# Two-layer transformer forward: delta-rule mixing, sparse attention, squared-ReLU MLPs

A Trainium2 kernel in Tile, and a series of changes to it. Each change is traced through the code, then its result is given.

The kernel is written as generators whose steps `Order` interleaves: a step yields an engine, a PSUM bank, a flag or a token, and then issues its instructions. Weights arrive as units of up to 1024 columns. All but those of `compress` are split into F32R parts `hi` and `lo`, and are multiplied as `hi` by both activation parts plus `lo` by the high part. Eight PSUM banks are handed out by `yield BANK` and returned by `release`. Flags and token counts fix the order in which dependent steps are issued, and Tile adds the semaphores for the data dependences between engines. `layer0`, `mlp` and `layer1` each add their result into `X`, and a `Norm` object starts on each block of `X` as it becomes ready.

## The inputs

The reference program's inputs, by name, type and shape:

~~~text
x: float32 [1, 256, 1024]
mix_norm: float32 [2, 1024]
mlp_norm: float32 [2, 1024]
w_up: float32 [2, 1024, 4096]
w_down: float32 [2, 4096, 1024]
final_norm: float32 [1024]
ev_w_in: float32 [1, 1024, 3600]
ev_qkv_conv: float32 [1, 4, 1536]
ev_a_log: float32 [1, 8]
ev_dt_bias: float32 [1, 8]
ev_o_norm: float32 [1, 64]
ev_sc_conv: float32 [1, 3, 512]
ev_w_out: float32 [1, 1024, 1024]
od_w_in: float32 [1, 1024, 2608]
od_cmp_pos: float32 [1, 32, 64]
od_cmp_k_w1: float32 [1, 2048, 256]
od_cmp_k_w2: float32 [1, 256, 64]
od_cmp_v_w1: float32 [1, 2048, 256]
od_cmp_v_w2: float32 [1, 256, 64]
od_w_out: float32 [1, 1024, 1024]
~~~

## The kernel

This version passes the check below. Parts that the changes do not touch are left out, as marked.

~~~python
from contextlib import ExitStack
import numpy as np
import concourse.bass as bass
import concourse.bacc as bacc
import concourse.tile as tile
from concourse import mybir
from concourse.bass_utils import run_bass_kernel_spmd
F32 = mybir.dt.float32
F32R = mybir.dt.float32r
BF16 = mybir.dt.bfloat16
I32 = mybir.dt.int32
AF = mybir.ActivationFunctionType
OP = mybir.AluOpType
AX = mybir.AxisListType
PSUM = bass.MemoryType.PSUM
D = 1024
T = 256
KT = D // 128
FF = 4096
NEG = -1e30
EPS = 1e-6
CH = 4096
UN = 1024
XBIAS, DBIAS, XB0 = 300, -400, 1e9
GM, GT, GO = 2, 1, 1
HEAD, CL = 0, 0
STORE, GST = (0, 2, 4, 6, 8), (2,)
FIRST, XS = (1,) * 8, ((1, 2), (2, 4), (4, 6), (6, 8))
PK, PW, PR, F1, GZ, ZP, LD, RT, P2 = 1, 0, 1, 1, 1, 1, 1, 21, 8
KPOOL, VPOOL, QPOOL, CVB = (), (), (0, 1, 2, 3), {'conv': 4, 'pool': 2}
TAP = {'V': 290}
CHAIN, EARLY, TOK_FIRST = 0, 16, False
BYDMA, DLAT = (), 4500
YIELD = (0.0, 0.0, 0.0)
TICK, BUSY = 10240 / 3, 1500.0
MAIN, SPLIT, SHARE, LIMIT, FLOOR, CAP, SPARE = 9, 0.5, 0.5, 300, -1500.0, 4000.0, 1
ORDER1 = ('kk', 'q0', 'kc', 'vg', 'cmp', 'q1', 'wo')
def _fm(w, ko):
    a = w.reshape(KT, 128, 4, 128)
    a = a.transpose(1, 0, 2, 3) if ko else a.transpose(1, 2, 0, 3)
    return a.reshape(128, CH)
def _plan():
    w = UN, (1,) * 4
    l1 = []
    for k in ORDER1:
        l1 += {'vg': [(560, (1,) * 8)], 'cmp': [(0, (UN,) * 8)], 'wo': [w, w]}.get(k, [w])
    return [(UN // 2, FIRST), (528, (1,) * 8)] + [w] * 7 + [w] * 16 + l1 + [w] * 16
def _layout(i):
    ev = i['ev_w_in'][0]
    od = i['od_w_in'][0]
    chunks = []
    seg = lambda w, a, b: w[:, a:b]
    tok = lambda w: w.reshape(KT, 128, -1).transpose(1, 0, 2).reshape(128, -1)
    first = [_fm(seg(ev, 512, 1024), not TOK_FIRST)]
    first.append(tok(np.concatenate([seg(ev, 1536, 1792), seg(ev, 2048, 2056),
                                      seg(ev, 1792, 2048), seg(ev, 2056, 2064)], axis=1)))
    chunks.extend(first[::-1] if TOK_FIRST else first)
    for c in (1024, 0, 2576, 3088, 2064):
        chunks.append(_fm(seg(ev, c, c + 512), False))
    eo = i['ev_w_out'][0].reshape(2, 4, 128, 1024)
    if HALF[0]:
        a = eo[::-1].reshape(8, 128, 2, 512).transpose(2, 1, 0, 3)
        chunks.extend(a.reshape(2, 128, CH))
    else:
        chunks.extend(eo[h].transpose(1, 0, 2).reshape(128, CH) for h in (1, 0))
    def mlp(l):
        up, dn = i['w_up'][l], i['w_down'][l]
        for c in range(8):
            chunks.append(_fm(up[:, c * 512:(c + 1) * 512], c == 0))
        d4 = dn.reshape(32, 128, 8, 128).transpose(2, 1, 0, 3)
        for m in range(8):
            chunks.append(d4[m].reshape(128, CH))
    mlp(0)
    part = {'kc': [_fm(seg(od, 1024, 1536), ORDER1[0] == 'kc')]}
    ks, vs, kw, vw = [od[:, a:a + 256] for a in (1536, 1792, 2048, 2304)]
    kk = np.stack([ks.reshape(D, 2, 128), kw.reshape(D, 2, 128)], axis=2)
    part['kk'] = [_fm(kk.reshape(D, 512), ORDER1[0] == 'kk')]
    gl = od[:, 2560:].reshape(D, 4, 4, 3).transpose(0, 3, 2, 1).reshape(D, 48)
    vg = np.concatenate([vs, gl[:, :24], vw, gl[:, 24:]], axis=1)
    part['vg'] = [np.concatenate([tok(vg[:, :280]), tok(vg[:, 280:])], axis=1) if VH else tok(vg)]
    part['cmp'] = [np.stack([i[n][0].reshape(16, 128, 256) for n in ('od_cmp_k_w1', 'od_cmp_v_w1')], axis=2)
                   .transpose(1, 0, 2, 3).reshape(128, 2 * CH)]
    q = od[:, :1024].reshape(D, 2, 2, 4, 64).transpose(0, 3, 1, 2, 4).reshape(D, 1024)
    for c in range(2):
        part[f'q{c}'] = [_fm(q[:, c * 512:(c + 1) * 512], False)]
    wo = i['od_w_out'][0].reshape(2, 2, 4, 64, 1024).transpose(2, 0, 1, 3, 4).reshape(1024, 1024)
    part['wo'] = [h.transpose(1, 0, 2).reshape(128, CH) for h in
                  (wo.reshape(8, 128, 2, 512).transpose(2, 0, 1, 3) if HALF[1] else wo.reshape(2, 4, 128, 1024))]
    for k in ORDER1:
        chunks.extend(part[k])
    mlp(1)
    par = {}
    col = lambda v: v.reshape(-1, 128).T
    rep = lambda v: np.broadcast_to(v.reshape(1, -1), (128, v.size))
    par['wn'] = np.concatenate([col(v) for v in (i['mix_norm'][0], i['mlp_norm'][0], i['mix_norm'][1],
                                                 i['mlp_norm'][1], i['final_norm'])], axis=1)
    par['ident'] = np.eye(128)
    par['hsel'] = np.kron(np.eye(2), np.ones((64, 1)))
    par['taps'] = i['ev_qkv_conv'][0].reshape(4, 12, 128).transpose(2, 1, 0).reshape(128, 48)
    par['alog'] = rep(i['ev_a_log'][0])
    par['dtb'] = rep(i['ev_dt_bias'][0])
# ... lines 102 to 114 left out
    par['rc'] = np.tile(np.concatenate([cs, cs, one]), (2, 1))
    par['rs'] = np.tile(np.concatenate([-sn, sn, zero]), (2, 1))
# ... lines 117 to 140 left out
class Order:
    OUT = {None: 0.0, 'PE': 175.0, 'V': 10.0, 'A': 10.0, 'G': 10.0, 'D': 1200.0}
    IN = {'PE': 43.0, 'V': 23.0, 'A': 23.0, 'G': 68.0, 'D': 60.0}
    OVER = {'PE': 0.0, 'V': 80.0, 'A': 95.0, 'G': 40.0, 'D': 0.0}
    def __init__(self, banks):
        self.free = {k: 1500.0 for k in self.IN}
        self.port = [0.0, 0.0, 0.0]
# ... lines 148 to 152 left out
    def spawn(self, gen, prio=None):
        c = self.cur
        if prio is None:
            prio = 1 if c is None or c.prio in (MAIN, SPLIT) else c.prio
        s = Stream(gen, prio, c)
        self.streams.append(s)
        self._next(s, None)
    def flag(self, name):
        self.flags.setdefault(name, self._now())
    def _now(self):
        c = self.cur
        return max(c.hold, c.t + self.OUT[c.last])
    def release(self, bank):
        self.banks.append((self._now(), self.held.pop(id(bank))[0]))
    def give(self, name):
        self.tokens[name].append(self._now())
    def _lag(self, s, eng):
        return 0.0 if eng == s.last else self.OUT[s.last] + self.IN[eng]
# ... lines 171 to 190 left out
    def idle(self, eng, bank):
        c = self.cur
        start = max(c.hold + self.IN[eng], c.t + self._lag(c, eng))
        return start - max(self.free[eng], self.since[id(bank)] + self.IN[eng])
    def later(self, ns):
        self.cur.t += ns
        self.cur.last = None
# ... lines 198 to 247 left out
    def __init__(self, gen, prio, parent):
        self.gen, self.prio, self.want = gen, prio, None
        self.t, self.last, self.hold = (parent.t, parent.last, parent.hold) if parent else (0.0, None, 0.0)
TABLES = {AF.Exp: ('e',), AF.Ln: ('l',), AF.Silu: ('s',), AF.Tanh: ('e', 's')}
class Timed:
    def __init__(self, order, name, eng):
        self.order, self.name, self.eng = order, name, eng
# ... lines 255 to 275 left out
    def other(self, op, a, k, aps, size):
# ... lines 277 to 290 left out
        if self.name == 'G':
            if op == 'memset':
                return 90 + 0.9 * n,
            if op in ('tensor_scalar', 'tensor_copy'):
                return 145 + 1.2 * n,
            col = any(list(x.ap)[-1][0] == 0 for x in aps)
            return 180 + (1.68 if col else 2.12) * n,
        need = TABLES.get(a[2] if op == 'activation' else None)
        swap = 0.0
        if need and self.order.table not in need:
            self.order.table, swap = need[0], 1283.0
        return (swap + (150 if aps[1].space == PSUM else 188) + 0.85 * n + 95 * isinstance(k.get('scale'), bass.AP)
                + 190 * ('accum_out' in k)),
BANK = ('bank',)
UB, SB, SPARE1 = 4, 8, 0
SLOTS, PTS = 4, 4
WARM, KEEP, KMAX = 11, 900.0, 8
ONE, WO, HALF, SOFT, TURN, VH = 1, 0, (0, 1), None, None, 1
class Ctx:
    pass
def build(nc, tc, wts, xin, parin, out, off):
    with ExitStack() as ctx, tc.manual_schedule():
        _build(ctx, nc, tc, wts, xin, parin, out, off)
def view(bank, *shape):
    v = bank[:, :int(np.prod(shape))]
    names = "abcd"[:len(shape)]
    return v.rearrange("p (%s) -> p %s" % (" ".join(names), " ".join(names)), **dict(zip(names, shape)))
def _build(ctx, nc, tc, wts, xin, parin, out, off):
    e = Ctx()
    order = e.order = Order(8)
    V, A, PE, G = e.eng = [Timed(order, n, x) for n, x in (('V', nc.vector), ('A', nc.scalar), ('PE', nc.tensor),
# ... lines 322 to 324 left out
    pool = lambda name, bufs=1, **k: ctx.enter_context(tc.tile_pool(name=name, bufs=bufs, **k))
# ... lines 326 to 331 left out
    order.get_bank = lambda i: psum.tile([128, 512], F32, name=f"b{i}")
    npar = off['rc'][0]
    par = const.tile([128, npar], F32, name="par")
    X = e.X = const.tile([128, KT, T], F32, name="X")
    e.rtab = const.tile([128, 2, T], F32, name="rtab")
    ones = const.tile([128, 1], F32, name="ones")
    e.zeros = const.tile([128, 512], BF16, name="zeros")
    def keep(bank):
        gap = order.idle('PE', bank)
        if gap > KEEP:
            n = min(int((gap - 400) / 215), KMAX)
            for _ in range(n):
                nc.tensor.matmul(bank, e.zeros[:, :128], e.zeros, start=True, stop=True)
            at = int(order.free['PE'] / TICK)
            order.cols[at] = order.cols.get(at, 0.0) + n * 512
    e.keep = keep
    def begin():
        yield 'V'
        V.memset(ones, 1.0)
        tmp.tile([128, 72], F32, name="gap", bufs=1)
# ... lines 352 to 354 left out
        A.activation(tmp.tile([128, 1], F32, name="tb", bufs=3), ones, AF.Copy)
# ... lines 356 to 386 left out
    def loads():
# ... lines 388 to 394 left out
        for p, (pos, k) in enumerate(pieces):
# ... lines 396 to 398 left out
            if not o:
                if slot >= SB:
                    yield 'flag', f'st{slot - SB}'
                st = stage.tile([128, UN], F32, name="st")
# ... lines 403 to 405 left out
    def splits(first):
        for i in range(first, len(units), 2):
# ... lines 408 to 413 left out
            hi = unitp.tile([128, UN + 64], F32R, name=f"uh{i % UB}", tag=f"uh{i % UB}")[:, 32:32 + UN]
            lo = unitp.tile([128, UN + 64], F32R, name=f"ul{i % UB}")[:, :UN]
# ... lines 416 to 431 left out
    def split_done(i):
# ... lines 433 to 436 left out
        flag(f'u{i}')
    def unit(keep=1):
        n = taken[0]
        taken[0] += 1
        if n >= keep:
            flag(f'ud{n - keep}')
        yield 'flag', f'u{n}'
        return made[n]
# ... lines 445 to 450 left out
    P = e.P = lambda k: par[:, off[k][0]:off[k][0] + off[k][1]]
    ident = e.ident = P('ident')
    def late_consts():
        yield 'flag', 'col0'
        make = lambda nm, dt: const.tile([128, 128], dt, name=nm)
# ... lines 456 to 462 left out
        t = tmp.tile([128, T], F32, name="t", bufs=3)[:, :128]
        G.tensor_add(t, P('strict'), ident)
        G.tensor_scalar(e.ngeb, t, -1.0, -NEG, op0=OP.add, op1=OP.mult)
    def mm512(acc, hi, lo, x, first, last):
        rhs = x.rearrange("p a t -> p (a t)")
        if first:
            PE.matmul(acc, hi, rhs, start=True, stop=False)
            PE.matmul(acc[:, :T], lo, x[:, 0], start=False, stop=last)
        else:
            PE.matmul(acc[:, :T], lo, x[:, 0], start=False, stop=False)
            PE.matmul(acc, hi, rhs, start=False, stop=last)
    def mm256(acc, hi, lo, xh, xl, first, last):
        PE.matmul(acc, hi, xh, start=first, stop=False)
        PE.matmul(acc, hi, xl, start=False, stop=False)
        PE.matmul(acc, lo, xh, start=False, stop=last)
    e.mm512, e.mm256 = mm512, mm256
    def banks(n):
        r = []
        for _ in range(n):
            b = yield BANK
            r.append(b)
        return r
    e.banks = banks
    def proj_ko(norm, evac, wide=True, prio=None, per=2):
        accs = yield from banks(4)
        def piece(k, m, u):
# ... lines 489 to 515 left out
    def proj_m(x, n, evac, wide=False):
        for m in range(n):
            hi, lo = yield from unit()
            acc = yield BANK
            for k in range(KT):
                if k % GM == 0:
                    yield 'PE'
                s = slice(k * 128, k * 128 + 128)
                if wide:
                    mm512(acc, hi[:, s], lo[:, s], x[:, k], k == 0, k == KT - 1)
                else:
                    mm256(acc[:, :T], hi[:, s], lo[:, s], x[:, k, 0], x[:, k, 1], k == 0, k == KT - 1)
            spawn(evac(m, acc))
    def proj_tok(norm, half, finish, prio=None):
        accs = yield from banks(4)
        for k in range(KT):
            hi, lo = yield from unit()
            yield 'flag', f'n{norm.idx}x{k}'
            for t in range(2):
                xt = norm.x[:, k, :, t * 128:t * 128 + 128]
                for b in range(2):
                    if b % GT == 0:
                        yield 'PE'
                    s = slice(b * half, b * half + half)
                    mm256(accs[2 * t + b][:, :half], xt[:, 0], xt[:, 1], hi[:, s], lo[:, s], k == 0, k == KT - 1)
        spawn(finish(accs), prio)
    def proj_tok2(norm, half, finish):
        for b in range(2):
            accs = yield from banks(2)
            for k in range(KT):
                if k % 2 == 0:
                    hi, lo = yield from unit()
                yield 'flag', f'n{norm.idx}x{k}'
                s = slice(k % 2 * half, k % 2 * half + half)
                for t in range(2):
                    yield 'PE'
                    xt = norm.x[:, k, :, t * 128:t * 128 + 128]
                    mm256(accs[t][:, :half], xt[:, 0], xt[:, 1], hi[:, s], lo[:, s], k == 0, k == KT - 1)
            spawn(finish(accs, b))
    e.proj_tok2 = proj_tok2
    def proj_out(x, ready, nxt):
        accs = yield from banks(4)
        for k in range(KT - 2):
            yield from ready(k)
            hi, lo = yield from unit()
            for m in range(8):
                if m % GO == 0:
                    yield 'PE'
                s = slice(m * 128, m * 128 + 128)
                mm256(view(accs[m // 2], 2, T)[:, m % 2], hi[:, s], lo[:, s], *x(k), k == 0 and m % 2 == 0, False)
        us = []
        for k in (KT - 2, KT - 1):
            yield from ready(k)
            u = yield from unit(1 + len(us))
            us.append(u)
        def evac(m, acc):
            yield 'V'
            V.tensor_add(X[:, m - 1:m + 1], X[:, m - 1:m + 1], view(acc, 2, T))
            release(acc)
            spawn(nxt.ready(m - 1))
            spawn(nxt.ready(m))
        for m in range(8):
            for k in (KT - 2, KT - 1):
                yield 'PE'
                hi, lo = us[k - KT + 2]
                s = slice(m * 128, m * 128 + 128)
                mm256(view(accs[m // 2], 2, T)[:, m % 2], hi[:, s], lo[:, s], *x(k), False, k == KT - 1 and m % 2 == 1)
            if m % 2:
                spawn(evac(m, accs[m // 2]))
        e.unit_done(2)
    def proj_half(x, ready, nxt):
        def evac(m, acc):
            yield 'V'
# ... lines 589 to 617 left out
    def addab(acc, dst):
        yield 'A'
        tb = tmp.tile([128, T], F32, name="tb", bufs=3)
# ... lines 621 to 629 left out
    def rsqrt(dst, v, n):
        t = tmp.tile([128, 16], F32, name="rqt", bufs=3)[:, :n]
# ... lines 632 to 640 left out
    class Norm:
        def __init__(self, idx, last=False):
            self.idx, self.last = idx, last
            self.w = par[:, off['wn'][0] + 8 * idx:off['wn'][0] + 8 * idx + 8]
            self.x = self.acc = None
            self.begun = self.count = self.sums = 0
        def ready(self, m):
            w = self.w[:, m:m + 1]
            if self.acc is None:
                self.acc = tmp.tile([128, T], F32, name="nacc", bufs=1)
                if not self.last:
                    x = actp.tile([128, KT * 2 * T + 64], F32R, name="x")[:, 16:16 + KT * 2 * T]
                    self.x = x.rearrange("p (k a t) -> p k a t", k=KT, a=2)
            if not self.last:
                pick = yield dict(A=400, V=261 + (XBIAS if self.idx else XB0))
                if pick == 'A':
                    A.activation(self.x[:, m, 0], X[:, m], AF.Copy, scale=w)
                else:
                    V.tensor_scalar(self.x[:, m, 0], X[:, m], w, None, op0=OP.mult)
                yield 'V'
                V.scalar_tensor_tensor(self.x[:, m, 1], X[:, m], w, self.x[:, m, 0].bitcast(F32),
                                       op0=OP.mult, op1=OP.subtract)
                flag(f'n{self.idx}x{m}')
            self.begun += 1
            first = self.begun == 1
            if not first:
                yield 'take', 'sq', 3
            yield 'A'
            self.count += 1
            last = self.count == KT
            sq = self.acc if first else tmp.tile([128, T], F32, name="sq", bufs=3)
            A.activation(sq, X[:, m], AF.Square)
            if first:
                flag(f'n{self.idx}first')
            else:
                yield 'flag', f'n{self.idx}first'
                if last:
                    yield 'flag', f'n{self.idx}sum'
                    spawn(self.finish(sq), 0)
                else:
                    pick = yield dict(V=334) if not self.idx else dict(G=687)
                    (V if pick == 'V' else G).tensor_add(self.acc, self.acc, sq)
                    order.give('sq')
                    self.sums += 1
                    if self.sums == KT - 2:
                        flag(f'n{self.idx}sum')
            if self.last:
                yield 'G'
                G.tensor_mul(X[:, m], X[:, m], w.to_broadcast([128, T]))
                flag(f'xw{m}')
        def finish(self, sq):
            if not self.last:
                yield 'V'
                V.tensor_add(self.acc, self.acc, sq)
                order.give('sq')
            parts = [self.acc, sq] if self.last else [self.acc]
            yield 'flag', 'par2'
            ss = yield BANK
            yield 'PE'
            if self.last:
                keep(ss)
            for i, x in enumerate(parts):
                for t in range(2):
                    PE.matmul(ss[:, t:t + 1], x[:, t * 128:t * 128 + 128], ones, start=(t == 0 and i == 0),
                              stop=(t == 1 and x is parts[-1]))
            yield 'V'
            ms = tmp.tile([128, 2], F32, name="ms")
            V.tensor_scalar(ms, ss[:, :2], 1.0 / D, EPS, op0=OP.mult, op1=OP.add)
            release(ss)
            self.col = const.tile([128, 2], F32, name="ncol", bufs=2)
            rsqrt(self.col, ms, 2)
            flag(f'col{self.idx}')
            rb = yield BANK
            yield 'PE'
            if self.last:
                keep(rb)
            for t in range(2):
                PE.transpose(rb[:, t * 128:t * 128 + 128], self.col[:, t:t + 1].to_broadcast([128, 128]), ident)
            if self.last:
                self.rows = rb[:, :T]
                flag('rows')
            yield 'A'
            self.rbc = const.tile([128, T], F32, name="rbc", bufs=2)
            A.activation(self.rbc, rb[:, :T], AF.Copy)
            if not self.last:
                release(rb)
            flag(f'norm{self.idx}')
    def main():
        n0 = Norm(0)
# ... lines 730 to 762 left out
def mlp(e, n, nxt):
    tc, tmp, X, order = e.tc, e.tmp, e.X, e.order
    V, A, PE, G = e.eng
    with tc.tile_pool(name="up", bufs=1) as up:
        U = up.tile([128, 32, 2, T], F32R, name="U")
        def evac(base):
            def f(m, acc):
                yield 'take', 'mlp', 3
                yield 'A'
                t = tmp.tile([128, T], F32, name="t", bufs=3)
                A.activation(t, acc[:, :T], AF.Relu)
                order.release(acc)
                u = up.tile([128, T], F32, name="u", bufs=3)
                A.activation(u, t, AF.Square)
                A.activation(U[:, base + m, 0], u, AF.Copy)
                yield 'V'
                V.tensor_sub(U[:, base + m, 1], u, U[:, base + m, 0].bitcast(F32))
                order.flag(f'U{n.idx}.{base + m}')
                order.give('mlp')
            return f
        yield from e.proj_ko(n, evac(0), wide=False)
        yield from e.proj_m(n.x, 28, evac(4))
        r2 = tmp.tile([128, T], F32, name="r2", bufs=1)
        def square():
            yield 'flag', f'norm{n.idx}'
            yield 'V'
            V.tensor_mul(r2, n.rbc, n.rbc)
            order.flag(f'r2.{n.idx}')
        order.spawn(square())
        def down(m, acc):
            yield 'flag', f'r2.{n.idx}'
            yield 'take', 'mlp', 3
            t = tmp.tile([128, T], F32, name="t", bufs=3)
            yield 'V'
            V.tensor_mul(t, acc[:, :T], r2)
            order.release(acc)
            V.tensor_add(X[:, m], X[:, m], t)
            order.give('mlp')
            order.spawn(nxt.ready(m))
        for m in range(KT):
            acc = yield BANK
            for k in range(32):
                if k % 8 == 0:
                    hi, lo = yield from e.unit()
                if m == 0:
                    yield 'flag', f'U{n.idx}.{k}'
                yield 'PE'
                s = slice(k % 8 * 128, k % 8 * 128 + 128)
                e.mm256(acc[:, :T], hi[:, s], lo[:, s], U[:, k, 0], U[:, k, 1], k == 0, k == 31)
            order.spawn(down(m, acc))
def layer0(e, n, nxt):
    nc, tc, tmp, X, P, ident, order = e.nc, e.tc, e.tmp, e.X, e.P, e.ident, e.order
    V, A, PE, G = e.eng
    rsqrt, hilo, banks = e.rsqrt, e.hilo, e.banks
    spawn, flag, release, give = order.spawn, order.flag, order.release, order.give
    with ExitStack() as ctx:
        p1 = ctx.enter_context(tc.tile_pool(name="g1", bufs=1))
        p2 = ctx.enter_context(tc.tile_pool(name="g2", bufs=2))
        m4 = ctx.enter_context(tc.tile_pool(name="m4", bufs=1))
        big = lambda nm, tag=None: p1.tile([128, 8, 64], F32, name=nm, tag=tag or nm)
        small = lambda nm, *sh: p1.tile([128, *sh], F32, name=nm)
        taps = P('taps').rearrange("p (m j) -> p m j", j=4)
        strict, triu = P('strict'), P('triu')
        K, Q = small("K", 4, T), small("Q", 4, T)
        KB = p1.tile([128, 4, T], F32, name="KB", tag="kb")
        Vf = p1.tile([128, 4, T], F32, name="Vf", tag="vf")
        AL = [small(f"al{c}", 8, 128) for c in range(2)]
# ... lines 830 to 836 left out
        pads = {k: [p1.tile([128, 4 + T], F32, name=f"pre{k}{i}") for i in range(2)] for k in ('conv', 'pool')}
        def padded(kind):
            pads[kind].append(pads[kind].pop(0))
            return pads[kind][-1]
        def clear():
# ... lines 842 to 844 left out
            for u in U64:
                G.memset(u, 0.0)
        def zab(accs):
            yield 'flag', 'col0'
            for t in range(2):
# ... lines 850 to 913 left out
        def spans(c, q, ngk):
# ... lines 915 to 922 left out
            for j in range(4):
                yield 'A'
                if E[c] is None:
                    E[c] = m4.tile([128, 8, 128], F32, name=f"E{c}")
# ... lines 927 to 932 left out
        def pool_conv(dst, pre, w, width):
# ... lines 934 to 936 left out
            for j in range(width - 1):
                yield 'G'
                t = p2.tile([128, T], F32, name="tap")
# ... lines 940 to 942 left out
        def conv_evac(m0, dst, done, pool=(), twice=False):
            left = [4]
            def evac(m, acc):
# ... lines 946 to 953 left out
                c = p2.tile([128, T], F32, name="cv" + kind, bufs=CVB[kind])
# ... lines 955 to 983 left out
        def norms(src, r, eps):
            b = yield BANK
            ssq = view(b, 2, 8)
            for j in range(4):
                yield 'A'
                sq = p2.tile([128, T], F32, name="lsq")
# ... lines 990 to 995 left out
            s2 = tmp.tile([128, 16], F32, name="s2", bufs=1)
# ... lines 997 to 1038 left out
        def invert(c):
# ... lines 1040 to 1042 left out
            tt = p1.tile([128, 8, 32], F32, name=f"tt{c}")
            lc = p1.tile([128, 8, 32], F32, name=f"lc{c}", tag=f"lz{c}")
            uc = p1.tile([128, 8, 32], F32, name=f"uc{c}")
            ys = p1.tile([128, 8, 32], F32, name=f"ys{c}")
# ... lines 1047 to 1107 left out
        S = small("S", 4, 64)
# ... lines 1109 to 1199 left out
        def output(c):
# ... lines 1201 to 1230 left out
            ss = tmp.tile([128, 8], F32, name="oss")
            V.tensor_reduce(ss, sq, axis=AX.X, op=OP.add)
            V.tensor_scalar(ss, ss, 1.0 / 64, EPS, op0=OP.mult, op1=OP.add)
            rs = tmp.tile([128, 8], F32, name="ors")
# ... lines 1235 to 1241 left out
            if c == 0:
                p1.tile([128, 40], F32, name="gap1")
                ya.extend(p1.tile([128, 4, T], F32R, name=f"ya{a}", tag=("kb", "yl")[a]) for a in range(2))
# ... lines 1245 to 1251 left out
        def cg_evac(m, acc):
            if m == 0:
# ... lines 1254 to 1256 left out
                sc['cg'] = p1.tile([128, 4, T], F32, name="CG", tag="vf")
                sc['r2'] = tmp.tile([128, T], F32, name="r2", bufs=1)
# ... lines 1259 to 1278 left out
        def bg_evac(m, acc):
# ... lines 1280 to 1282 left out
            if not yb:
                yb.extend(m4.tile([128, 4, T], F32R, name=f"yb{a}") for a in range(2))
            yield 'V'
            t = p2.tile([128, T], F32, name="bgt", tag="lsq")
# ... lines 1287 to 1299 left out
        else:
            yield from e.proj_ko(n, conv_evac(4, K, 'k', KPOOL, True), wide=False, prio=CHAIN, per=1)
            yield from e.proj_tok(n, 264, zab, CHAIN if ZP else None)
        yield from e.proj_m(n.x, 4, conv_evac(8, Vf, 'v', VPOOL))
        yield from e.proj_m(n.x, 4, conv_evac(0, Q, 'q', QPOOL))
        yield from e.proj_m(n.x, 4, cg_evac)
        yield from e.proj_m(n.x, 4, hs_evac)
        yield from e.proj_m(n.x, 4, bg_evac)
        def ready(k):
            if k < 4:
                yield 'flag', f'yb{k}'
            else:
                yield 'flag', 'ya0'
                yield 'flag', 'ya1'
        yield from (e.proj_half if HALF[0] else e.proj_out)(lambda k: [y[:, k % 4] for y in (yb if k < 4 else ya)], ready, nxt)
def layer1(e, n, nxt):
    nc, tc, tmp, X, P, ident, order = e.nc, e.tc, e.tmp, e.X, e.P, e.ident, e.order
    V, A, PE, G = e.eng
    hilo, banks = e.hilo, e.banks
    spawn, flag, release, give = order.spawn, order.flag, order.release, order.give
    with ExitStack() as ctx:
        p1 = ctx.enter_context(tc.tile_pool(name="a1", bufs=1))
        p2 = ctx.enter_context(tc.tile_pool(name="a2", bufs=2))
        small = lambda nm, *sh: p1.tile([128, *sh], F32, name=nm)
        KC = p1.tile([128, 2, 4, 128], F32, name="kc", tag="px1_4")
        rtab, rope = e.rtab, small("rope", 2, T)
        rs8, hcol = small("rs8", 2), small("hcol", 2)
        swap = [(i + 8) % 16 if i < 16 else i for i in range(32)]
        KD = p1.tile([128, 2, 2, 2, T], F32R, name="KD")
        KL = p1.tile([128, 2, 2, 2, T], F32R, name="KL")
        VT, gate = small("VT", 2, 2, 256), small("gate", 2, 48)
        gates = gate.rearrange("p t (b i g) -> p t b i g", b=3, i=4)
        KCB = small("KCB", 2, 2, 16)
        VCB = [small(f"VCB{p}", 128) for p in range(2)]
        VCB2 = [[p1.tile([128, 128], F32R, name=f"vcb{p}{a}") for a in range(2)] if CL else VCB[p] for p in range(2)]
        hv = small("hv", 2, 4, 32)
        ohl = [None] * 4
        pcs = [small(f"pc{b}", 2, 4, 32) for b in range(2)]
        cneg = P('cneg').rearrange("p (t n) -> p t n", t=2)
        valid = P('valid').rearrange("p (t n) -> p t n", t=2)
        def clear():
            yield 'G'
            for t in (*VCB, *pcs, KCB, hv):
                G.memset(t, 0.0)
            flag('cleared')
            for s in range(2):
                yield 'G'
                G.memset(KL[64 - 64 * s:128 - 64 * s, s].bitcast(F32), 0.0)
            flag('KL')
        def scales():
            yield 'flag', 'norm2'
            yield 'V'
            for t, f in ((rs8, 0.125), (hcol, 0.5)):
                V.tensor_scalar(t, n.col, f, None, op0=OP.mult)
            flag('scales')
            yield 'G'
            G.tensor_mul(rope, rtab, n.rbc[:, None, :].to_broadcast([128, 2, T]))
            flag('rope')
            yield 'V'
            V.tensor_scalar(rtab, rope, 0.125, None, op0=OP.mult)
            flag('ropeq')
        def copy(dst, src, eng):
            n = int(np.prod(src.shape[1:]))
            ps = src.space == PSUM
            pick = yield dict(A=(52 if ps else 95) + 0.83 * n, V=68 + (1.04 if ps else 0.52) * n) if PK else eng
            if pick == 'A':
                A.activation(dst, src, AF.Copy)
            else:
                V.tensor_copy(dst, src)
# ... lines 1369 to 1381 left out
        p1.tile([128, 16], F32, name="gap1")
        blk = [p1.tile([128, 16, 64], F32, name=f"blk{i}", tag=f"ohl{i}") for i in range(2)]
# ... lines 1384 to 1394 left out
        def ks_evac(m, acc):
# ... lines 1396 to 1398 left out
            t = p2.tile([128, T], F32, name="kst", tag="pts", bufs=PTS)
# ... lines 1400 to 1402 left out
            sw = p2.tile([128, T], F32, name="sw", tag="pts", bufs=PTS)
# ... lines 1404 to 1408 left out
            V.tensor_add(t, t, sw)
            own = [slice(64 * s, 64 * s + 64) for s in range(2)]
            for s in range(2):
                yield from copy(KD[own[s], s, m // 2, m % 2], t[own[s]], 'A')
            for s in range(2):
                yield from copy(KD[own[1 - s], s, m // 2, m % 2], t[own[s]], 'V')
            yield 'V'
            for s in range(2):
                V.tensor_sub(KL[own[s], s, m // 2, m % 2], t[own[s]], KD[own[s], s, m // 2, m % 2].bitcast(F32))
            give('ks')
            flag(f'ks{m}')
        def v_part(a, t, b):
            yield 'A'
            A.activation(gate[:, t, 24 * b:24 * b + 24], a[:, 256:280], AF.Tanh, scale=hcol[:, t:t + 1])
            A.activation(VT[:, t, b], a[:, :256], AF.Copy, scale=n.col[:, t:t + 1])
            release(a)
        def v_done():
            yield 'V'
            V.tensor_scalar(gate, gate, 0.5, 0.5, op0=OP.mult, op1=OP.add)
            flag('VT')
        def v_evac(accs):
            yield 'flag', 'scales'
            for t in range(2):
                for b in range(2):
                    yield from v_part(accs[2 * t + b], t, b)
            yield from v_done()
        def v_half(accs, b):
            yield 'flag', 'scales'
            if b:
                yield 'flag', 'v0'
            for t in range(2):
                yield from v_part(accs[t], t, b)
            flag(f'v{b}')
            if b:
                yield from v_done()
        def compress():
            for i in range(2):
                yield 'flag', f'blocks{i}'
            hb = yield BANK
            for k in range(16):
                if k % 2 == 0:
                    w, done = yield from e.whole()
                yield 'PE'
                for i in range(2):
                    o = k % 2 * 512 + i * 256
                    PE.matmul(hb[64 * i:64 * i + 64, :256], blk[i][:, k], w[:, o:o + 256], start=(k == 0),
                              stop=(k == 15))
                if k % 2:
                    flag(done)
            spawn(compressed(hb))
        def compressed(hb):
            yield 'flag', 'cleared'
            yield 'A'
            hid = p1.tile([128, 256], F32, name="hid")
# ... lines 1463 to 1472 left out
            hk = p1.tile([128, 2, 4, 16], F32, name="hk")
# ... lines 1474 to 1506 left out
        def attend(i, p, QQ, use):
# ... lines 1508 to 1512 left out
            r = p2.tile([128, T], F32, name="qrot")
            sw = p2.tile([128, T], F32, name="swq")
# ... lines 1515 to 1521 left out
            V.tensor_add(r, r, sw)
            yield 'take', 'qr', 3
            qr = p2.tile([128, 2, T], F32R, name="qr", bufs=3)
            own = [slice(64 * s, 64 * s + 64) for s in range(2)]
            for s in range(2):
                yield from copy(qr[own[s], s], r[own[s]], 'A')
            yield 'V'
            for s in range(2):
                V.tensor_sub(qr[own[1 - s], s], r[own[s]], qr[own[s], s].bitcast(F32))
            give('rope')
            nm, den = (p2.tile([128, 2, 2, 2], F32, name=k, bufs=SLOTS) for k in ("nm", "den"))
            PX = [p1.tile([128, 2, 2, 128 * (t + 1)], F32, name=f"px{t}_{u % SLOTS}") for t in range(2)]
            yield 'flag', 'KL'
            for b in range(2):
                yield 'flag', f'ks{2 * p + b}'
            for t in range(2):
                n = 128 * (t + 1)
                one = ONE and not t
                if one:
                    b = yield BANK
                    bk, sc = [b, b], [view(b, 2, 2, n)[:, s] for s in range(2)]
                else:
                    bk = yield from banks(2)
                    sc = [view(b, 2, n) for b in bk]
                q = slice(t * 128, t * 128 + 128)
                yield 'PE'
                e.keep(bk[0])
                for s in range(2):
                    PE.matmul(sc[s], qr[:, s, q], KD[:, s, p, :, :n], start=not (one and s), stop=False)
                yield 'PE'
                for s in range(2):
                    PE.matmul(sc[s], qr[:, s, q], KL[:, s, p, :, :n], start=False, stop=False)
                yield 'PE'
                for s in range(2):
                    PE.matmul(sc[s][:, :, n - 128:], e.identb, e.ngeb[:, None, :].to_broadcast([128, 2, 128]),
                              start=False, stop=not one or s == 1)
                    if not one:
                        spawn(soften(u, s, t, bk[s], sc[s], PX, nm, den), SOFT)
                if one:
                    spawn(soften2(u, bk[0], PX, nm, den))
            give('qr')
            spawn(weigh(i, p, PX, den))
            spawn(combine(i, p, PX))
        def soften(u, s, t, bank, sc, PX, nm, den):
            yield 'V'
            V.tensor_reduce(nm[:, t, s], sc, axis=AX.X, op=OP.max, negate=True)
            for b in range(2):
                yield 'A'
                A.activation(PX[t][:, s, b], sc[:, b], AF.Exp, bias=nm[:, t, s, b:b + 1],
                             accum_out=den[:, t, s, b:b + 1])
            release(bank)
            flag(f'px{u}.{s}{t}')
        def soften2(u, bank, PX, nm, den):
            sc = view(bank, 2, 2, 128)
            yield 'V'
            V.tensor_reduce(nm[:, 0], sc, axis=AX.X, op=OP.max, negate=True)
            for s in range(2):
                for b in range(2):
                    yield 'A'
                    A.activation(PX[0][:, s, b], sc[:, s, b], AF.Exp, bias=nm[:, 0, s, b:b + 1],
                                 accum_out=den[:, 0, s, b:b + 1])
                flag(f'px{u}.{s}0')
            release(bank)
        def weigh(i, p, PX, den):
            u = 2 * i + p
            for t in range(2):
# ... lines 1588 to 1606 left out
        def compare(i, QQ, use):
# ... lines 1608 to 1618 left out
            sm = p2.tile([128, 2, 4, 15], F32, name="sm")
# ... lines 1620 to 1623 left out
            cm = p2.tile([128, 2, 4], F32, name="cm")
# ... lines 1625 to 1645 left out
            if CL:
                pct = p2.tile([128, 2, 2, 128], F32R, name="pct", bufs=2)
                yield from hilo(pct[:, 0], pct[:, 1], pt)
            else:
                yield 'A'
                pct = p2.tile([128, 2, 128], F32, name="pct", bufs=3)
# ... lines 1652 to 1656 left out
        def combine(i, p, PX):
# ... lines 1658 to 1660 left out
            O = ob[:, :T]
            turns, spreads = [4], [2]
            for b in range(2):
                yield 'flag', f'pw{u}.{b}'
                tss = [None, None]
                for s in range(2):
                    spawn(turn(u, b, s, PX, tss, turns), TURN)
                spawn(spread(i, p, b, tss, O, spreads))
            yield 'flag', f'pv{u}'
            yield 'flag', 'cmp1'
# ... lines 1671 to 1673 left out
            if CL:
                x = pct.rearrange("p a t q -> p a (t q)")
                e.mm256(O, *VCB2[p], x[:, 0], x[:, 1], False, True)
            else:
                PE.matmul(O, VCB2[p], pct.rearrange("p t q -> p (t q)"), start=False, stop=True)
            left[0] -= 1
            if not left[0]:
                give('pct')
            if ohl[i] is None:
                ohl[i] = p1.tile([128, 2, 2, T], F32R, name=f"ohl{i}", tag=f"ohl{i}")
            yield from hilo(ohl[i][:, 0, p], ohl[i][:, 1, p], O)
            release(ob)
            flag(f'o{u}')
        def turn(u, b, s, PX, tss, left):
            tb = yield BANK
            tp = tb[:, :384]
            yield 'take', 'pts', PTS
            yield 'PE'
            e.keep(tb)
            PE.transpose(tp[:, :128], PX[0][:, s, b], ident)
            PE.transpose(tp[:, 128:256], PX[1][:, s, b, :128], ident)
            PE.transpose(tp[:, 256:], PX[1][:, s, b, 128:], ident)
            left[0] -= 1
            if not left[0]:
                give(f'slot{u % SLOTS}')
            ts = p2.tile([128, 384], F32, name="pts", tag="pts", bufs=PTS)
            yield from copy(ts, tp, 'V' if s else 'A')
            release(tb)
            tss[s] = ts
            flag(f'ts{u}.{b}{s}')
        def spread(i, p, b, tss, O, left):
            for s in range(2):
                yield 'flag', f'ts{2 * i + p}.{b}{s}'
            yield 'PE'
            for s in range(2):
                g = 2 * p + s
                PE.matmul(O[64 * s:64 * s + 64], VT[:, 0, b, g * 64:g * 64 + 64], tss[s][:, :256],
                          start=left[0] == 2, stop=False)
            for s in range(2):
                g = 2 * p + s
                PE.matmul(O[64 * s:64 * s + 64, 128:], VT[:, 1, b, g * 64:g * 64 + 64], tss[s][:, 256:],
                          start=False, stop=False)
                give('pts')
            left[0] -= 1
            if not left[0]:
                flag(f'pv{2 * i + p}')
        cur = {}
        def q_evac(base):
            def f(m, acc):
                i, p = divmod(base + m, 2)
                if p == 0:
                    yield 'take', 'QQ', 3
                    cur[i] = p2.tile([128, 2, T], F32, name="QQ", bufs=3), [3], [2]
                    flag(f'QQ{i}')
                yield 'flag', f'QQ{i}'
                QQ, uses, left = cur[i]
                def use():
                    uses[0] -= 1
                    if not uses[0]:
                        give('QQ')
                yield from copy(QQ[:, p], acc[:, :T], 'V' if p else 'A')
                release(acc)
                spawn(attend(i, p, QQ, use), 1 + 0.1 * (2 * i + p))
                left[0] -= 1
                if not left[0]:
                    spawn(compare(i, QQ, use), 1 + 0.2 * i)
            return f
        spawn(clear())
        spawn(scales())
        for k in ORDER1:
            if k in ('kc', 'kk'):
# ... lines 1745 to 1747 left out
                else:
                    yield from e.proj_m(n.x, 4, evac, wide=wide)
            elif k == 'vg':
                yield from (e.proj_tok2(n, 280, v_half) if VH else e.proj_tok(n, 280, v_evac))
            elif k == 'cmp':
                yield from compress()
            elif k in ('q0', 'q1'):
                yield from e.proj_m(n.x, 4, q_evac(4 * int(k[1])))
        def ready(k):
            yield 'flag', f'o{k}'
        yield 'flag', f'o{WO}'
        yield from (e.proj_half if HALF[1] else e.proj_out)(lambda k: [ohl[k // 2][:, a, k % 2] for a in range(2)], ready, nxt)
def kernel(**inputs):
    i = {k: np.asarray(v) for k, v in inputs.items()}
    wts, xt, par, off = _layout(i)
    nc = bacc.Bacc("TRN2", target_bir_lowering=False, num_devices=1)
    arrays, aps = {}, []
    for name, a in (("wts", wts), ("xt", xt), ("par", par)):
        arrays[name] = a
        aps.append(nc.dram_tensor(name, a.shape, mybir.dt.from_np(a.dtype), kind="ExternalInput").ap())
    out = nc.dram_tensor("out_0_dram", (128, KT, T), F32, kind="ExternalOutput").ap()
    with tile.TileContext(nc) as tc:
        build(nc, tc, *aps, out, off)
    r = run_bass_kernel_spmd(nc, [arrays], core_ids=[0])
    o = np.asarray(r.results[0]["out_0_dram"])
    return np.ascontiguousarray(o.transpose(2, 1, 0).reshape(1, T, D))
~~~

## The check

Each version is built for the chip and then run in the instruction-level simulator with its race detector on. The run must end, and the outputs must be finite and agree with the reference within bounds. A version can fail by a data race (a PSUM bank conflict among them), a semaphore race, a deadlock, NaN or inf, wrong values, a read of memory that it has not written, or a refusal by the build. The simulator fills memory that was never written with NaN and refuses most reads of bytes that still belong to an earlier tile. Tile gives a tile its slot at its first write; tiles of one tag take their slots in the order in which the code first writes them, while other ready work may be reordered; a deadlock over slots is found when the kernel is built.

## Change 1, to the kernel above

~~~diff
--- before.py
+++ after.py
@@ -697,8 +697,6 @@
             yield 'flag', 'par2'
             ss = yield BANK
             yield 'PE'
-            if self.last:
-                keep(ss)
             for i, x in enumerate(parts):
                 for t in range(2):
                     PE.matmul(ss[:, t:t + 1], x[:, t * 128:t * 128 + 128], ones, start=(t == 0 and i == 0),
@@ -712,8 +710,6 @@
             flag(f'col{self.idx}')
             rb = yield BANK
             yield 'PE'
-            if self.last:
-                keep(rb)
             for t in range(2):
                 PE.transpose(rb[:, t * 128:t * 128 + 128], self.col[:, t:t + 1].to_broadcast([128, 128]), ident)
             if self.last:
@@ -1311,7 +1307,7 @@
             else:
                 yield 'flag', 'ya0'
                 yield 'flag', 'ya1'
-        yield from (e.proj_half if HALF[0] else e.proj_out)(lambda k: [y[:, k % 4] for y in (yb if k < 4 else ya)], ready, nxt)
+        yield from e.proj_out(lambda k: [y[:, k % 4] for y in (yb if k < 4 else ya)], ready, nxt)
 def layer1(e, n, nxt):
     nc, tc, tmp, X, P, ident, order = e.nc, e.tc, e.tmp, e.X, e.P, e.ident, e.order
     V, A, PE, G = e.eng
~~~

The change drops the two `keep` calls that `Norm.finish` makes for the last norm and has `layer0` call `e.proj_out` directly instead of choosing by `HALF[0]`. Two things are to be checked: whether every column of `ss` and `rb` that is read is written by the matmuls and transposes left in `finish`, and whether `_layout` packs the `ev_w_out` chunks in the order `proj_out` reads.

For the last norm `parts` is `[self.acc, sq]`, so four matmuls remain on `ss`. Only the first has `start=(t == 0 and i == 0)` true. The Trainium skill's page "PSUM — Partial Sum Buffer" states that such a matmul clears the written-bits of its whole bank. The matmul for `i` = 0, `t` = 1 therefore overwrites column 1, and the two for `sq` add to columns 0 and 1. `V.tensor_scalar(ms, ss[:, :2]` reads exactly these two columns. On `rb` the two transposes write columns 0–127 and 128–255, and `A.activation(self.rbc, rb[:, :T], AF.Copy)` reads those 256. Nothing that `keep` left in either bank was an operand, and every other norm already runs both steps without `keep`.

`HALF` is `(0, 1)`, so the old expression evaluated to `e.proj_out` already. `_layout` tests the same 0 and packs `eo[1]`, then `eo[0]`, each as four row blocks of 1024 columns. `proj_out` takes one such block per `k`, using `yb` for `k` 0–3 and `ya` for 4–7. Weights and operands keep their pairing.

Verdict: it passes the check.

Result: the version passed the check.

## Change 2, to the kernel above

This one passes the check and is taken as given; some later changes start from it.

~~~diff
--- before.py
+++ after.py
@@ -77,7 +77,7 @@
     part['kk'] = [_fm(kk.reshape(D, 512), ORDER1[0] == 'kk')]
     gl = od[:, 2560:].reshape(D, 4, 4, 3).transpose(0, 3, 2, 1).reshape(D, 48)
     vg = np.concatenate([vs, gl[:, :24], vw, gl[:, 24:]], axis=1)
-    part['vg'] = [np.concatenate([tok(vg[:, :280]), tok(vg[:, 280:])], axis=1) if VH else tok(vg)]
+    part['vg'] = [tok(vg)]
     part['cmp'] = [np.stack([i[n][0].reshape(16, 128, 256) for n in ('od_cmp_k_w1', 'od_cmp_v_w1')], axis=2)
                    .transpose(1, 0, 2, 3).reshape(128, 2 * CH)]
     q = od[:, :1024].reshape(D, 2, 2, 4, 64).transpose(0, 3, 1, 2, 4).reshape(D, 1024)
@@ -305,7 +305,7 @@
 UB, SB, SPARE1 = 4, 8, 0
 SLOTS, PTS = 4, 4
 WARM, KEEP, KMAX = 11, 900.0, 8
-ONE, WO, HALF, SOFT, TURN, VH = 1, 0, (0, 1), None, None, 1
+ONE, WO, HALF, SOFT, TURN = 1, 0, (0, 0), None, None
 class Ctx:
     pass
 def build(nc, tc, wts, xin, parin, out, off):
@@ -539,20 +539,6 @@
                     s = slice(b * half, b * half + half)
                     mm256(accs[2 * t + b][:, :half], xt[:, 0], xt[:, 1], hi[:, s], lo[:, s], k == 0, k == KT - 1)
         spawn(finish(accs), prio)
-    def proj_tok2(norm, half, finish):
-        for b in range(2):
-            accs = yield from banks(2)
-            for k in range(KT):
-                if k % 2 == 0:
-                    hi, lo = yield from unit()
-                yield 'flag', f'n{norm.idx}x{k}'
-                s = slice(k % 2 * half, k % 2 * half + half)
-                for t in range(2):
-                    yield 'PE'
-                    xt = norm.x[:, k, :, t * 128:t * 128 + 128]
-                    mm256(accs[t][:, :half], xt[:, 0], xt[:, 1], hi[:, s], lo[:, s], k == 0, k == KT - 1)
-            spawn(finish(accs, b))
-    e.proj_tok2 = proj_tok2
     def proj_out(x, ready, nxt):
         accs = yield from banks(4)
         for k in range(KT - 2):
@@ -1417,30 +1403,18 @@
                 V.tensor_sub(KL[own[s], s, m // 2, m % 2], t[own[s]], KD[own[s], s, m // 2, m % 2].bitcast(F32))
             give('ks')
             flag(f'ks{m}')
-        def v_part(a, t, b):
-            yield 'A'
-            A.activation(gate[:, t, 24 * b:24 * b + 24], a[:, 256:280], AF.Tanh, scale=hcol[:, t:t + 1])
-            A.activation(VT[:, t, b], a[:, :256], AF.Copy, scale=n.col[:, t:t + 1])
-            release(a)
-        def v_done():
-            yield 'V'
-            V.tensor_scalar(gate, gate, 0.5, 0.5, op0=OP.mult, op1=OP.add)
-            flag('VT')
         def v_evac(accs):
             yield 'flag', 'scales'
             for t in range(2):
                 for b in range(2):
-                    yield from v_part(accs[2 * t + b], t, b)
-            yield from v_done()
-        def v_half(accs, b):
-            yield 'flag', 'scales'
-            if b:
-                yield 'flag', 'v0'
-            for t in range(2):
-                yield from v_part(accs[t], t, b)
-            flag(f'v{b}')
-            if b:
-                yield from v_done()
+                    yield 'A'
+                    a = accs[2 * t + b]
+                    A.activation(gate[:, t, 24 * b:24 * b + 24], a[:, 256:280], AF.Tanh, scale=hcol[:, t:t + 1])
+                    A.activation(VT[:, t, b], a[:, :256], AF.Copy, scale=n.col[:, t:t + 1])
+                    release(a)
+            yield 'V'
+            V.tensor_scalar(gate, gate, 0.5, 0.5, op0=OP.mult, op1=OP.add)
+            flag('VT')
         def compress():
             for i in range(2):
                 yield 'flag', f'blocks{i}'
@@ -1531,7 +1505,6 @@
             give('rope')
             nm, den = (p2.tile([128, 2, 2, 2], F32, name=k, bufs=SLOTS) for k in ("nm", "den"))
             PX = [p1.tile([128, 2, 2, 128 * (t + 1)], F32, name=f"px{t}_{u % SLOTS}") for t in range(2)]
-            yield 'flag', 'KL'
             for b in range(2):
                 yield 'flag', f'ks{2 * p + b}'
             for t in range(2):
@@ -1748,7 +1721,7 @@
                 else:
                     yield from e.proj_m(n.x, 4, evac, wide=wide)
             elif k == 'vg':
-                yield from (e.proj_tok2(n, 280, v_half) if VH else e.proj_tok(n, 280, v_evac))
+                yield from e.proj_tok(n, 280, v_evac)
             elif k == 'cmp':
                 yield from compress()
             elif k in ('q0', 'q1'):
~~~

## Change 3, on top of change 2

~~~diff
--- before.py
+++ after.py
@@ -305,7 +305,7 @@
 UB, SB, SPARE1 = 4, 8, 0
 SLOTS, PTS = 4, 4
 WARM, KEEP, KMAX = 11, 900.0, 8
-ONE, WO, HALF, SOFT, TURN = 1, 0, (0, 0), None, None
+ONE, WO, HALF = 1, 0, (0, 0)
 class Ctx:
     pass
 def build(nc, tc, wts, xin, parin, out, off):
@@ -1312,7 +1312,7 @@
         rs8, hcol = small("rs8", 2), small("hcol", 2)
         swap = [(i + 8) % 16 if i < 16 else i for i in range(32)]
         KD = p1.tile([128, 2, 2, 2, T], F32R, name="KD")
-        KL = p1.tile([128, 2, 2, 2, T], F32R, name="KL")
+        KL = p1.tile([128, 2, 2, T], F32R, name="KL")
         VT, gate = small("VT", 2, 2, 256), small("gate", 2, 48)
         gates = gate.rearrange("p t (b i g) -> p t b i g", b=3, i=4)
         KCB = small("KCB", 2, 2, 16)
@@ -1328,10 +1328,6 @@
             for t in (*VCB, *pcs, KCB, hv):
                 G.memset(t, 0.0)
             flag('cleared')
-            for s in range(2):
-                yield 'G'
-                G.memset(KL[64 - 64 * s:128 - 64 * s, s].bitcast(F32), 0.0)
-            flag('KL')
         def scales():
             yield 'flag', 'norm2'
             yield 'V'
@@ -1400,7 +1396,7 @@
                 yield from copy(KD[own[1 - s], s, m // 2, m % 2], t[own[s]], 'V')
             yield 'V'
             for s in range(2):
-                V.tensor_sub(KL[own[s], s, m // 2, m % 2], t[own[s]], KD[own[s], s, m // 2, m % 2].bitcast(F32))
+                V.tensor_sub(KL[own[s], m // 2, m % 2], t[own[s]], KD[own[s], s, m // 2, m % 2].bitcast(F32))
             give('ks')
             flag(f'ks{m}')
         def v_evac(accs):
@@ -1523,13 +1519,13 @@
                     PE.matmul(sc[s], qr[:, s, q], KD[:, s, p, :, :n], start=not (one and s), stop=False)
                 yield 'PE'
                 for s in range(2):
-                    PE.matmul(sc[s], qr[:, s, q], KL[:, s, p, :, :n], start=False, stop=False)
+                    PE.matmul(sc[s], qr[own[s], s, q], KL[own[s], p, :, :n], start=False, stop=False)
                 yield 'PE'
                 for s in range(2):
                     PE.matmul(sc[s][:, :, n - 128:], e.identb, e.ngeb[:, None, :].to_broadcast([128, 2, 128]),
                               start=False, stop=not one or s == 1)
                     if not one:
-                        spawn(soften(u, s, t, bk[s], sc[s], PX, nm, den), SOFT)
+                        spawn(soften(u, s, t, bk[s], sc[s], PX, nm, den))
                 if one:
                     spawn(soften2(u, bk[0], PX, nm, den))
             give('qr')
@@ -1637,7 +1633,7 @@
                 yield 'flag', f'pw{u}.{b}'
                 tss = [None, None]
                 for s in range(2):
-                    spawn(turn(u, b, s, PX, tss, turns), TURN)
+                    spawn(turn(u, b, s, PX, tss, turns))
                 spawn(spread(i, p, b, tss, O, spreads))
             yield 'flag', f'pv{u}'
             yield 'flag', 'cmp1'
~~~

The change stores `KL` without its zero halves, contracts the low-part score matmuls over the 64 partitions `own[s]`, and drops `SOFT` and `TURN`. Two things are to be checked: whether `qr[own[s], s, q]` and `KL[own[s], p]` give the product the zero-padded form gave, and whether the two 64-row matmuls never write one PSUM bank at the same time when `one` holds.

`clear` used to zero `KL[64 - 64 * s:128 - 64 * s, s]`, so only the 64 partitions of `own[s]` contributed to the low-part product. The new `V.tensor_sub` stores the same difference at `KL[own[s], m // 2, m % 2]`. `KL[own[s], p, :, :n]` reads both blocks of index `p`, against the high query half `qr[own[s], s, q]`. The product is the same, and no zeros are needed.

At `t` = 0 `one` is true, because `ONE` is 1. Then `bk` is `[b, b]`, and `sc` divides one bank into columns 0–255 and 256–511. The low matmul for `s` = 0 now has its stationary operand on partitions 0–63, the one for `s` = 1 on 64–127, and both write all 128 output partitions of that bank. They are consecutive on the tensor engine, with no wait between them. The Trainium skill's page "PSUM — Partial Sum Buffer" says that different row tiles cannot access one bank at once and that software must synchronize them. Disjoint columns do not help. The 256-column writes collide.

Verdict: it fails with a data race.

Result: the version failed with a data race.

~~~text
PsumBankConflict: PSUM bank conflict (core 0): PE WRITE(b2_5513) and the earlier PE WRITE(b2_5513) both use PSUM bank 2, partitions 0-31, and nothing orders them: the earlier instruction is PE instruction #3531 and engine PE is only synchronized with PE instructions through #3504. PSUM collision: two Tensor Engine matmuls from different row tiles (stationary operands at SBUF partitions 0 and 64, tiling mode 64x128) write the same PSUM bank quadrant (partitions 0-127 and 0-127) without ordering. The PE array runs different row tiles of one tiling mode concurrently; on trn2 this is NRT error 1004 (PSUM_COLLISION) at 4 or more fp32 columns per matmul and silently wrong sums at 1-2 columns. Order the two with a semaphore wait, or put them on different banks. (neuron-cc's scheduler fences such pairs, in a pass concourse does not run; Tile serializes the accesses to each PSUM bank.)
[cut]
~~~

## Change 4, on top of change 2

~~~diff
--- before.py
+++ after.py
@@ -305,7 +305,7 @@
 UB, SB, SPARE1 = 4, 8, 0
 SLOTS, PTS = 4, 4
 WARM, KEEP, KMAX = 11, 900.0, 8
-ONE, WO, HALF, SOFT, TURN = 1, 0, (0, 0), None, None
+ONE, WO, HALF = 1, 0, (0, 0)
 class Ctx:
     pass
 def build(nc, tc, wts, xin, parin, out, off):
@@ -1312,7 +1312,7 @@
         rs8, hcol = small("rs8", 2), small("hcol", 2)
         swap = [(i + 8) % 16 if i < 16 else i for i in range(32)]
         KD = p1.tile([128, 2, 2, 2, T], F32R, name="KD")
-        KL = p1.tile([128, 2, 2, 2, T], F32R, name="KL")
+        KL = p1.tile([128, 2, 2, T], F32R, name="KL")
         VT, gate = small("VT", 2, 2, 256), small("gate", 2, 48)
         gates = gate.rearrange("p t (b i g) -> p t b i g", b=3, i=4)
         KCB = small("KCB", 2, 2, 16)
@@ -1328,10 +1328,6 @@
             for t in (*VCB, *pcs, KCB, hv):
                 G.memset(t, 0.0)
             flag('cleared')
-            for s in range(2):
-                yield 'G'
-                G.memset(KL[64 - 64 * s:128 - 64 * s, s].bitcast(F32), 0.0)
-            flag('KL')
         def scales():
             yield 'flag', 'norm2'
             yield 'V'
@@ -1400,7 +1396,7 @@
                 yield from copy(KD[own[1 - s], s, m // 2, m % 2], t[own[s]], 'V')
             yield 'V'
             for s in range(2):
-                V.tensor_sub(KL[own[s], s, m // 2, m % 2], t[own[s]], KD[own[s], s, m // 2, m % 2].bitcast(F32))
+                V.tensor_sub(KL[own[s], m // 2, m % 2], t[own[s]], KD[own[s], s, m // 2, m % 2].bitcast(F32))
             give('ks')
             flag(f'ks{m}')
         def v_evac(accs):
@@ -1519,17 +1515,18 @@
                 q = slice(t * 128, t * 128 + 128)
                 yield 'PE'
                 e.keep(bk[0])
-                for s in range(2):
-                    PE.matmul(sc[s], qr[:, s, q], KD[:, s, p, :, :n], start=not (one and s), stop=False)
-                yield 'PE'
-                for s in range(2):
-                    PE.matmul(sc[s], qr[:, s, q], KL[:, s, p, :, :n], start=False, stop=False)
+                high = lambda s: PE.matmul(sc[s], qr[:, s, q], KD[:, s, p, :, :n], start=not (one and s), stop=False)
+                low = lambda s: PE.matmul(sc[s], qr[own[s], s, q], KL[own[s], p, :, :n], start=False, stop=False)
+                for f, s in ((high, 0), (low, 0), (high, 1), (low, 1)) if one else ((high, 0), (high, 1), (low, 0), (low, 1)):
+                    f(s)
+                    if f is high and s and not one:
+                        yield 'PE'
                 yield 'PE'
                 for s in range(2):
                     PE.matmul(sc[s][:, :, n - 128:], e.identb, e.ngeb[:, None, :].to_broadcast([128, 2, 128]),
                               start=False, stop=not one or s == 1)
                     if not one:
-                        spawn(soften(u, s, t, bk[s], sc[s], PX, nm, den), SOFT)
+                        spawn(soften(u, s, t, bk[s], sc[s], PX, nm, den))
                 if one:
                     spawn(soften2(u, bk[0], PX, nm, den))
             give('qr')
@@ -1637,7 +1634,7 @@
                 yield 'flag', f'pw{u}.{b}'
                 tss = [None, None]
                 for s in range(2):
-                    spawn(turn(u, b, s, PX, tss, turns), TURN)
+                    spawn(turn(u, b, s, PX, tss, turns))
                 spawn(spread(i, p, b, tss, O, spreads))
             yield 'flag', f'pv{u}'
             yield 'flag', 'cmp1'
~~~

The change stores `KL` without zero halves, contracts its matmuls over `own[s]`, reorders them through `high` and `low` when `one` holds, and drops `SOFT` and `TURN`. Two things are to be checked: whether matmuls from different row groups never overlap in one PSUM bank, and whether `high(1)`, issued after `low(0)` without `start`, finds its columns' written-bits clear.

At `t` = 0 `one` is true and `bk` is `[b, b]`, so all four products go to one bank. The tuple issues `high(0)`, `low(0)`, `high(1)`, `low(1)`. `low(0)` has its stationary operand `qr[own[0], 0, q]` on partitions 0–63, and `low(1)` has `qr[own[1], 1, q]` on partitions 64–127. These are two row tiles, and each writes 256 columns on all 128 output partitions. `high(1)` stands between them in issue order, but it is another tensor-engine matmul and carries no wait for `low(0)`. The Trainium skill's page "PSUM — Partial Sum Buffer" leaves the ordering of different row tiles on one bank to software. No line of the loop supplies it, and the only added `yield 'PE'` is under `not one`. The two low writes are an unordered pair on one bank.

The written-bits are in order. `high(0)` starts, clears the bank's bits and sets columns 0–255; `low(0)` adds there. `high(1)` finds columns 256–511 clear and overwrites them. The race alone breaks the version.

Verdict: it fails with a data race.

Result: the version failed with a data race.

~~~text
PsumBankConflict: PSUM bank conflict (core 0): PE WRITE(b2_5513) and the earlier PE WRITE(b2_5513) both use PSUM bank 2, partitions 0-31, and nothing orders them: the earlier instruction is PE instruction #3530 and engine PE is only synchronized with PE instructions through #3504. PSUM collision: two Tensor Engine matmuls from different row tiles (stationary operands at SBUF partitions 0 and 64, tiling mode 64x128) write the same PSUM bank quadrant (partitions 0-127 and 0-127) without ordering. The PE array runs different row tiles of one tiling mode concurrently; on trn2 this is NRT error 1004 (PSUM_COLLISION) at 4 or more fp32 columns per matmul and silently wrong sums at 1-2 columns. Order the two with a semaphore wait, or put them on different banks. (neuron-cc's scheduler fences such pairs, in a pass concourse does not run; Tile serializes the accesses to each PSUM bank.)
[cut]
~~~

## Change 5, to the kernel above

~~~diff
--- before.py
+++ after.py
@@ -58,11 +58,8 @@
     for c in (1024, 0, 2576, 3088, 2064):
         chunks.append(_fm(seg(ev, c, c + 512), False))
     eo = i['ev_w_out'][0].reshape(2, 4, 128, 1024)
-    if HALF[0]:
-        a = eo[::-1].reshape(8, 128, 2, 512).transpose(2, 1, 0, 3)
-        chunks.extend(a.reshape(2, 128, CH))
-    else:
-        chunks.extend(eo[h].transpose(1, 0, 2).reshape(128, CH) for h in (1, 0))
+    for h in (1, 0):
+        chunks.append(eo[h].transpose(1, 0, 2).reshape(128, CH))
     def mlp(l):
         up, dn = i['w_up'][l], i['w_down'][l]
         for c in range(8):
@@ -77,7 +74,7 @@
     part['kk'] = [_fm(kk.reshape(D, 512), ORDER1[0] == 'kk')]
     gl = od[:, 2560:].reshape(D, 4, 4, 3).transpose(0, 3, 2, 1).reshape(D, 48)
     vg = np.concatenate([vs, gl[:, :24], vw, gl[:, 24:]], axis=1)
-    part['vg'] = [np.concatenate([tok(vg[:, :280]), tok(vg[:, 280:])], axis=1) if VH else tok(vg)]
+    part['vg'] = [tok(vg)]
     part['cmp'] = [np.stack([i[n][0].reshape(16, 128, 256) for n in ('od_cmp_k_w1', 'od_cmp_v_w1')], axis=2)
                    .transpose(1, 0, 2, 3).reshape(128, 2 * CH)]
     q = od[:, :1024].reshape(D, 2, 2, 4, 64).transpose(0, 3, 1, 2, 4).reshape(D, 1024)
~~~

The change makes `_layout` pack the `ev_w_out` chunks and the `vg` part in one fixed order each, without testing `HALF[0]` or `VH`. Two things are to be checked: whether the `ev_w_out` order is the one that `layer0`'s output projection reads under the present `HALF`, and whether the columns of `tok(vg)` fall where the projection selected by `VH` slices each unit.

`HALF` is `(0, 1)`, so the removed test took its else branch and packed `eo[1]`, then `eo[0]`. The new loop appends the same two arrays in the same order. `layer0` selects `e.proj_out`, which reads one 1024-column row block per `k`. This place holds.

`VH` is still 1, so `layer1` runs `e.proj_tok2(n, 280, v_half)`. `_plan` cuts `vg` into eight units of 560 columns. `tok(vg)` puts row block j into unit j, 280 columns for `b` = 0 followed by 280 for `b` = 1. `proj_tok2` takes a unit only when `k % 2 == 0`, reads columns 0–279 for that `k` and 280–559 for the next, and uses four units per `b`.

For `b` = 0, `k` = 1 multiplies activation block 1 by row block 0 of the other half, and `k` = 2 uses row block 1. For `b` = 1, `k` = 0 uses row block 4. Of sixteen pairs only (0, 0) and (1, 7) match. All 4480 columns are present, so nothing is unwritten, but `VT` and `gate` hold wrong sums that reach the output.

Verdict: it gives wrong values.

Result: the version gave wrong values.

~~~text
output 0 (1, 256, 1024): relative error 5.474e-01 (under 2e-2 is asked for); farthest at (0, 164, 802): -325.1005554199219 for 250.0808868408203
~~~

## Change 6, on top of change 2

~~~diff
--- before.py
+++ after.py
@@ -58,11 +58,8 @@
     for c in (1024, 0, 2576, 3088, 2064):
         chunks.append(_fm(seg(ev, c, c + 512), False))
     eo = i['ev_w_out'][0].reshape(2, 4, 128, 1024)
-    if HALF[0]:
-        a = eo[::-1].reshape(8, 128, 2, 512).transpose(2, 1, 0, 3)
-        chunks.extend(a.reshape(2, 128, CH))
-    else:
-        chunks.extend(eo[h].transpose(1, 0, 2).reshape(128, CH) for h in (1, 0))
+    for h in (1, 0):
+        chunks.append(eo[h].transpose(1, 0, 2).reshape(128, CH))
     def mlp(l):
         up, dn = i['w_up'][l], i['w_down'][l]
         for c in range(8):
@@ -84,8 +81,7 @@
     for c in range(2):
         part[f'q{c}'] = [_fm(q[:, c * 512:(c + 1) * 512], False)]
     wo = i['od_w_out'][0].reshape(2, 2, 4, 64, 1024).transpose(2, 0, 1, 3, 4).reshape(1024, 1024)
-    part['wo'] = [h.transpose(1, 0, 2).reshape(128, CH) for h in
-                  (wo.reshape(8, 128, 2, 512).transpose(2, 0, 1, 3) if HALF[1] else wo.reshape(2, 4, 128, 1024))]
+    part['wo'] = [h.transpose(1, 0, 2).reshape(128, CH) for h in wo.reshape(2, 4, 128, 1024)]
     for k in ORDER1:
         chunks.extend(part[k])
     mlp(1)
@@ -1505,6 +1501,7 @@
             give('rope')
             nm, den = (p2.tile([128, 2, 2, 2], F32, name=k, bufs=SLOTS) for k in ("nm", "den"))
             PX = [p1.tile([128, 2, 2, 128 * (t + 1)], F32, name=f"px{t}_{u % SLOTS}") for t in range(2)]
+            yield 'flag', 'KL'
             for b in range(2):
                 yield 'flag', f'ks{2 * p + b}'
             for t in range(2):
~~~

The change makes `_layout` pack the `ev_w_out` and `wo` chunks without testing `HALF`, and restores the wait on flag `KL` in `attend`. Two things are to be checked: whether both fixed chunk orders are those that the projections selected by `HALF` read, and whether `clear` raises `KL` after its memsets without waiting on anything that `attend` holds.

`HALF` is `(0, 0)` in the version it starts from, so both removed tests took the branch that is now written out. The `ev_w_out` chunks are `eo[1]`, then `eo[0]`, four row blocks of 1024 columns each. `proj_out` takes one block per `k` and pairs `yb` with 0–3 and `ya` with 4–7. For `wo`, row 128 · `k` + 64 · s + d follows the transposed head order. `wo.reshape(2, 4, 128, 1024)` gives blocks 0–3 and 4–7, and `ohl[k // 2][:, a, k % 2]` is the operand of block `k`. `HALF[1]` selects `e.proj_out` here too, so both orders match their reader.

`clear` in `layer1` issues six memsets in its first `'G'` step and one half of `KL` in each of the next two, and then raises `KL`. It has no flag wait, no `take` and no bank, and it was spawned before any projection of `layer1`. `attend` waits before it asks for its score banks. Its `qr` token is of no use to `clear`, so the wait ends. Both zero halves are then issued ahead of the score matmuls.

Verdict: it passes the check.

Result: the version passed the check.

## Change 7, on top of change 2

~~~diff
--- before.py
+++ after.py
@@ -683,8 +683,6 @@
             yield 'flag', 'par2'
             ss = yield BANK
             yield 'PE'
-            if self.last:
-                keep(ss)
             for i, x in enumerate(parts):
                 for t in range(2):
                     PE.matmul(ss[:, t:t + 1], x[:, t * 128:t * 128 + 128], ones, start=(t == 0 and i == 0),
@@ -698,8 +696,6 @@
             flag(f'col{self.idx}')
             rb = yield BANK
             yield 'PE'
-            if self.last:
-                keep(rb)
             for t in range(2):
                 PE.transpose(rb[:, t * 128:t * 128 + 128], self.col[:, t:t + 1].to_broadcast([128, 128]), ident)
             if self.last:
@@ -1297,7 +1293,7 @@
             else:
                 yield 'flag', 'ya0'
                 yield 'flag', 'ya1'
-        yield from (e.proj_half if HALF[0] else e.proj_out)(lambda k: [y[:, k % 4] for y in (yb if k < 4 else ya)], ready, nxt)
+        yield from e.proj_out(lambda k: [y[:, k % 4] for y in (yb if k < 4 else ya)], ready, nxt)
 def layer1(e, n, nxt):
     nc, tc, tmp, X, P, ident, order = e.nc, e.tc, e.tmp, e.X, e.P, e.ident, e.order
     V, A, PE, G = e.eng
@@ -1505,6 +1501,7 @@
             give('rope')
             nm, den = (p2.tile([128, 2, 2, 2], F32, name=k, bufs=SLOTS) for k in ("nm", "den"))
             PX = [p1.tile([128, 2, 2, 128 * (t + 1)], F32, name=f"px{t}_{u % SLOTS}") for t in range(2)]
+            yield 'flag', 'KL'
             for b in range(2):
                 yield 'flag', f'ks{2 * p + b}'
             for t in range(2):
~~~

The change drops the two `keep` calls in `Norm.finish`, has `layer0` call `e.proj_out` directly, and restores the wait on flag `KL` in `attend`. Two things are to be checked: whether every column read from `ss` and `rb` is written by the remaining matmuls and transposes, and whether `clear` raises `KL` without depending on a stream that waits behind `attend`.

Four matmuls remain on `ss` for the last norm: two values of `t` for `self.acc`, then two for `sq`. The one with `t` = 0 and `i` = 0 starts and clears the bank's written-bits. Column 1 is then overwritten by the next matmul, and the `sq` pair adds to both columns. `ss[:, :2]` is all that is read. The two transposes fill `rb` columns 0–255, and `rb[:, :T]` spans exactly 256. The dummy products of `keep` supplied none of these values, and every other norm already runs both steps without `keep`. `HALF` is `(0, 0)`, so the conditional in `layer0` already gave `e.proj_out`, and the chunk order follows the same zero.

`clear` in `layer1` runs three `'G'` steps and raises `KL` after the second half is zeroed. Its body contains no flag wait, no `take` and no `yield BANK`, and `spawn(clear())` precedes the projections of `layer1`. `attend` may hold a `qr` token at its wait, but no score bank yet, and `clear` uses neither. The flag cannot depend on a stream behind `attend`, and it places the memsets before the `KL` matmuls.

Verdict: it passes the check.

Result: the version passed the check.
